# A change to a kernel

A Trainium2 kernel in Tile for eight cores. Each change is traced through the code before it is run; then its result is given, and at the end why.

## The inputs

From the reference program:

~~~python
D_MODEL = 2048
BATCH = 1
SEQ = 256
DEPTH = 1
N_MEM = 256
HEAD_DIM = 128
N_ATTN_HEADS = 8
ATTN_WIDTH = N_ATTN_HEADS * HEAD_DIM
CONV_CH = D_MODEL // 2
MIX_WIDTH = ATTN_WIDTH + CONV_CH
IN_WIDTH = 3 * ATTN_WIDTH + 2 * CONV_CH
CONV_K = 31
MOBA_BLOCK = 256
MOBA_TOPK = 3
Q_CHUNK = 64
N_BUCKETS = 32
MAX_DISTANCE = 2048
N_CROSS_HEADS = 4
CROSS_HEAD_DIM = 128
CROSS_WIDTH = N_CROSS_HEADS * CROSS_HEAD_DIM
D_FF = 4 * D_MODEL
EPS = 1e-6
kernel_name = "hybrid_moba_conformer_xattn_block"
_drawn_inputs = setup_float32
def setup_float32(seed: int = 0) -> dict:
    key = jax.random.key(0)
    ks = jax.random.split(key, 24)
    f32 = jnp.float32
    nrm = lambda k, shape, s: jax.random.normal(k, shape, f32) * s
    gain = lambda k, shape: 1.0 + 0.02 * jax.random.normal(k, shape, f32)
    L = DEPTH
    return {
        "x": jax.random.normal(ks[0], (BATCH, SEQ, D_MODEL), f32),
        "mem": jax.random.normal(ks[1], (BATCH, N_MEM, D_MODEL), f32),
        "g_mix": gain(ks[2], (L, D_MODEL)),
        "w_in": nrm(ks[3], (L, D_MODEL, IN_WIDTH), D_MODEL ** -0.5),
        "conv_w": nrm(ks[4], (L, CONV_K, CONV_CH), CONV_K ** -0.5),
        "conv_b": nrm(ks[5], (L, CONV_CH), 0.02),
        "conv_ln_g": gain(ks[6], (L, CONV_CH)),
        "conv_ln_b": nrm(ks[7], (L, CONV_CH), 0.02),
        "w_out": nrm(ks[8], (L, MIX_WIDTH, D_MODEL), MIX_WIDTH ** -0.5),
        "rel_bias": nrm(ks[9], (N_BUCKETS, N_ATTN_HEADS), 0.5),
        "g_cross": gain(ks[10], (L, D_MODEL)),
        "g_mem": gain(ks[11], (L, D_MODEL)),
        "wq_c": nrm(ks[12], (L, D_MODEL, CROSS_WIDTH), D_MODEL ** -0.5),
        "wk_c": nrm(ks[13], (L, D_MODEL, CROSS_WIDTH), D_MODEL ** -0.5),
        "wv_c": nrm(ks[14], (L, D_MODEL, CROSS_WIDTH), D_MODEL ** -0.5),
        "wo_c": nrm(ks[15], (L, CROSS_WIDTH, D_MODEL), CROSS_WIDTH ** -0.5),
        "g_mlp": gain(ks[16], (L, D_MODEL)),
        "w1": nrm(ks[17], (L, D_MODEL, D_FF), D_MODEL ** -0.5),
        "w2": nrm(ks[18], (L, D_FF, D_MODEL), D_FF ** -0.5),
        "g_final": gain(ks[19], (D_MODEL,)),
    }
def setup_float32(seed=0):
    import zlib
    import numpy as np
    out = dict(_drawn_inputs(seed))
    spreads = {}
    factors = {'g_mix': 5.311,
     'conv_b': 3.026,
     'conv_ln_g': 5.439,
     'conv_ln_b': 6.724,
     'g_cross': 8.0,
     'g_mem': 8.0,
     'g_mlp': 10.147,
     'g_final': 8.443}
    for name, (base, spread) in spreads.items():
        noise = np.random.default_rng([zlib.crc32(name.encode()), seed]).standard_normal(out[name].shape)
        drawn = base * np.exp(spread * noise) if base else spread * noise
        out[name] = __import__('jax').numpy.asarray(drawn.astype(out[name].dtype))
    for name, factor in factors.items():
        out[name] = (out[name] * factor).astype(out[name].dtype)
    return out
def setup_inputs():
    return {k: jnp.asarray(v).astype(jnp.bfloat16) for k, v in setup_float32(0).items()}
~~~

## The kernel

This version passes the check below.

~~~python
import math
import ml_dtypes
import numpy as np
import concourse.bass as bass
from concourse import mybir
BF = mybir.dt.bfloat16
F32 = mybir.dt.float32
HF = mybir.dt.float16
ACT = mybir.ActivationFunctionType
OP = mybir.AluOpType
AX = mybir.AxisListType
GROUPS = [list(range(8))]
CORES = ("core_a", "core_b", "hbm")
EPS = 1e-6
NEG = -1e30
SCALE = 128 ** -0.5
E_ = mybir.EngineType
ENGINES = (E_.PE, E_.Pool, E_.SP, E_.Activation, E_.DVE)
def input_shard_spec():
    return {
        "mem": (None, "hbm", None),
        "g_cross": (None, CORES),
        "g_mlp": (None, CORES),
        "g_final": (CORES,),
        "wq_c": (None, CORES, None),
        "wo_c": (None, None, CORES),
        "conv_w": (None, None, CORES),
        "conv_b": (None, CORES),
        "conv_ln_g": (None, CORES),
        "conv_ln_b": (None, CORES),
        "rel_bias": (None, CORES),
        "wk_c": (None, None, ("core_a", "core_b")),
        "wv_c": (None, None, ("core_a", "core_b")),
        "w1": (None, None, CORES),
        "w2": (None, CORES, None),
    }
def _bucket_onehot():
    n_buckets, max_distance = 32, 2048
    max_exact = n_buckets // 2
    dist = np.arange(256)
    nf = np.maximum(dist, max_exact).astype(np.float32)
    large = max_exact + (
        np.log(nf / np.float32(max_exact)) / np.float32(math.log(max_distance / max_exact))
        * np.float32(n_buckets - max_exact)
    ).astype(np.int32)
    large = np.minimum(large, n_buckets - 1)
    bucket = np.where(dist < max_exact, dist, large)
    onehot = np.zeros((64, 384), np.float32)
    for i in range(384):
        d = 255 - i
        onehot[bucket[d] if d >= 0 else 32, i] = 1.0
    return onehot.astype(ml_dtypes.bfloat16)
def kernel(tc, ins, outs):
    nc = tc.nc
    x, mem, out = ins["x"][0], ins["mem"][0], outs[0][0]
    w_in, w_out = ins["w_in"][0], ins["w_out"][0]
    pid = nc.sync.partition_id()
    onehot_d = nc.inline_tensor(_bucket_onehot(), name="bucket_onehot")
    escr = nc.dram_tensor("bias_row", [1, 384], BF)
    with (
        tc.tile_pool(name="sb", bufs=1) as sb,
        tc.tile_pool(name="psum", bufs=1, space=bass.MemoryType.PSUM) as pp,
    ):
        def T(shape, dt, name, **kw):
            return sb.tile(shape, dt, name=name, **kw)
        free_banks = list(range(8))
        bank_ids, kept = {}, []
        def bank(name, keep=False):
            i = free_banks.pop(0)
            if not keep:
                free_banks.append(i)
            p = pp.tile([128, 512], F32, name=name, tag=f"bank{i}")
            bank_ids[id(p)] = i
            kept.append(p)
            return p
        sync_dep = mybir.DependencyInfo(mybir.DependencyClass.Sync, mybir.DependencyReason.DATA)
        issued = []
        def load(dst, src, after=None, depth=None):
            inst = nc.sync.dma_start(out=dst, in_=src)
            if after is not None:
                tc.add_manual_dep(inst.ins, after.ins.name, sync_dep, reason="issue time")
            if depth is not None and len(issued) >= depth:
                tc.add_manual_dep(inst.ins, issued[-depth].ins.name, sync_dep, reason="queue depth")
            issued.append(inst)
            return inst
        xt = [T([128, 2048], BF, f"xt{t}", tag=f"x{t}") for t in range(2)]
        wA = [T([128, 8, 2, 128], BF, f"wA{i}", tag=f"wA{i}") for i in range(2)]
        wB = [T([128, 8, 3, 128], BF, f"wB{i}") for i in range(2)]
        vec = T([64, 128], BF, "vec")
        vec2 = T([32, 128], BF, "vec2")
        oh = T([64, 384], BF, "oh")
        rb = T([64, 1], BF, "rb")
        gfb = T([128, 256], BF, "gfb")
        gmem = T([128, 16], BF, "gmem")
        xc = T([128, 2, 256], BF, "xc")
        memt = T([128, 2048], BF, "memt", tag="memt")
        wk = T([128, 16, 128], BF, "wk", tag="wk")
        wv = T([128, 16, 128], BF, "wv", tag="wv")
        wo2 = T([128, 2, 2048], BF, "wo2")
        wq = T([128, 2, 512], BF, "wq")
        woc = T([128, 4, 256], BF, "woc")
        w1t = [T([128, 1024], BF, f"w1_{g}") for g in range(16)]
        st_all = T([128, 8, 4], F32, "st_all")
        st1_all = [T([128, 8, 1], F32, f"st1_all{t}") for t in range(2)]
        st2_all = [T([128, 8, 1], F32, f"st2_all{t}") for t in range(2)]
        st3_all = [T([128, 8, 4], F32, f"st3_all{b}") for b in range(2)]
        k_all = T([128, 8, 128], HF, "k_all")
        v_all = T([128, 8, 128], HF, "v_all")
        r2 = [[T([128, 8, 128], HF, f"r2_{t}_{k}") for k in range(2)] for t in range(2)]
        r3 = [T([128, 8, 64], HF, f"r3_{t}") for t in range(2)]
        r7 = [T([128, 8, 64], HF, f"r7_{t}") for t in range(2)]
        r4 = [[T([128, 8, 128], BF, f"r4_{t}_{k}") for k in range(2)] for t in range(2)]
        PIECES = [[128, 128], [128, 96, 32]]
        r5 = [[T([128, 8, n], BF, f"r5_{b}_{i}") for i, n in enumerate(PIECES[b])] for b in range(2)]
        r6 = [T([128, 8, 256], BF, f"r6_{b}") for b in range(2)]
        CW, GM, CB, LG, LB, GC, GP = 0, 31, 0, 1, 2, 3, 5
        warm = T([128, 256], BF, "warm")
        nc.vector.memset(warm[:], 0.0)
        nc.vector.memset(vec2[:], 0.0)
        nc.scalar.dma_start(out=vec[GM : GM + 16, :], in_=ins["g_mix"][0].rearrange("(a b) -> a b", b=128))
        nc.scalar.dma_start(out=vec[0:31, :], in_=ins["conv_w"][0])
        xv = x.rearrange("(t p) d -> p t d", p=128)
        load(xt[0][:], xv[:, 0, :])
        issued.append(nc.scalar.dma_start(out=xt[1][:], in_=xv[:, 1, :]))
        wi = w_in.rearrange("(k p) (s c) -> p k s c", p=128, c=1024)
        def load_in(dst, kg, s_, s0):
            load(dst[kg][:, :, s_, :], wi[:, 8 * kg : 8 * kg + 8, s0 + s_, bass.ds(pid * 128, 128)], depth=4)
        for kg, s_ in ((0, 1), (0, 0), (1, 1)):
            load_in(wA, kg, s_, 3)
            if (kg, s_) == (0, 1):
                nc.sync.dma_start(out=rb[0:32, :], in_=ins["rel_bias"][:, :])
                nc.sync.dma_start(out=oh[:], in_=onehot_d[:, :])
        for h_ in range(2):
            load(wA[1][:, 4 * h_ : 4 * h_ + 4, 0, :], wi[:, 8 + 4 * h_ : 12 + 4 * h_, 3, bass.ds(pid * 128, 128)], depth=4)
        for kg, s_ in ((0, 0), (0, 1), (1, 0), (1, 1)):
            load_in(wB, kg, s_, 0)
        load_in(wB, 0, 2, 0)
        identf = T([128, 128], F32, "identf")
        ident = T([128, 128], BF, "ident")
        identh = T([128, 128], HF, "identh")
        jrev = T([128, 128], BF, "jrev")
        ones_b = T([128, 1], BF, "ones_b")
        mean_b = T([128, 1], BF, "mean_b")
        mhalf = T([128, 2], F32, "mhalf")
        hbuf = T([128, 288], HF, "hbuf")
        nc.vector.memset(rb[32:64, :], NEG)
        nc.gpsimd.memset(mhalf[:], -0.5)
        nc.gpsimd.memset(ident[:], 0.0)
        nc.gpsimd.affine_select(
            out=ident[:], in_=ident[:], compare_op=OP.not_equal, fill=1.0, base=0,
            pattern=[[-1, 128]], channel_multiplier=1,
        )
        nc.gpsimd.memset(jrev[:], 0.0)
        nc.gpsimd.affine_select(
            out=jrev[:], in_=jrev[:], compare_op=OP.not_equal, fill=1.0, base=-127,
            pattern=[[1, 128]], channel_multiplier=1,
        )
        nc.vector.memset(mean_b[:], 1.0 / 1024)
        nc.vector.memset(ones_b[:], 1.0)
        nc.vector.memset(hbuf[:, 0:32], 0.0)
        nc.vector.tensor_copy(identf[:], ident[:])
        nc.vector.tensor_copy(identh[:], ident[:])
        for o_, n_ in ((CB, "conv_b"), (LG, "conv_ln_g"), (LB, "conv_ln_b")):
            nc.gpsimd.dma_start(out=vec2[o_ : o_ + 1, :], in_=ins[n_][:, :])
        for o_, n_ in ((GC, "g_cross"), (GP, "g_mlp")):
            nc.gpsimd.dma_start(out=vec2[o_ : o_ + 2, :], in_=ins[n_][0].rearrange("(a b) -> a b", b=128))
        nc.gpsimd.dma_start(out=gmem[:], in_=ins["g_mem"][0].rearrange("(p k) -> p k", k=16))
        shared = [st_all, *st1_all, *st2_all, *st3_all, k_all, v_all, *r2[0], *r2[1], *r3, *r7, *r4[0], *r4[1], *r5[0], *r5[1], *r6]
        with (
            tc.manual_schedule(engines=set(ENGINES)),
            tc.collective(replica_groups=GROUPS, sems=len(shared) + 3, shared_outs=[b[:] for b in shared]) as cc,
        ):
            sems = iter(cc.sems)
            def gather(dst, src):
                s = next(sems)
                dst = dst if isinstance(dst, bass.AP) else dst[:]
                inc = cc.remote_dma_broadcast_einops(dst, src, remote_sem=s, repeat="R p f -> S p R f")
                cc.wait_inc(s, inc, acquire=[dst])
            def alltoall(dst, src):
                s = next(sems)
                inc = cc.remote_dma_broadcast_einops(dst[:], src, remote_sem=s, rearrange="R P S F -> S P R F")
                cc.wait_inc(s, inc, acquire=[dst[:]])
            mm = nc.tensor.matmul
            head = (nc.tensor.partition_id() // 2) * 2
            psw = bank("keep_warm")
            for i in range(12):
                mm(psw[:, 0:256], lhsT=warm[:, 0:128], rhs=warm[:], start=(i == 0), stop=(i == 11))
            RD = 2048 ** -0.5
            def split16(name, src):
                hl = T([128, 2, src.shape[1]], HF, name)
                nc.vector.tensor_copy(hl[:, 0, :], src)
                nc.vector.tensor_tensor(hl[:, 1, :], src, hl[:, 0, :], op=OP.subtract)
                return hl
            def row_bcast(ps, hl):
                for i in range(hl.shape[2]):
                    for e in range(2):
                        mm(ps[:, 128 * i : 128 * i + 128], lhsT=hl[:, e, i : i + 1].to_broadcast([128, 128]), rhs=identh[:],
                           start=(e == 0), stop=(e == 1))
            def fill(n):
                if n:
                    ps = bank("keep_warm")
                    for i in range(n):
                        mm(ps[:, 0:256], lhsT=ident[:], rhs=wq[:, 0, 0:256], start=(i == 0), stop=(i == n - 1))
            def rstd_of(dst, ms, eps=EPS):
                nc.gpsimd.tensor_scalar(dst, ms, eps, None, op0=OP.add)
                nc.gpsimd.tensor_tensor(dst, dst, mhalf[:, 0 : dst.shape[1]], op=OP.pow)
            xss = T([128, 2], F32, "xss")
            junk = T([128, 2048], BF, "junk")
            for t in range(2):
                nc.scalar.activation(junk[:], xt[t][:], ACT.Square, scale=RD, accum_out=xss[:, t : t + 1])
            xrs = T([128, 2], F32, "xrs")
            gmf = T([128, 16], F32, "gmf")
            xTs = [T([128, 8, 256], HF, f"xT{i}", tag=f"xT{i}") for i in range(2)]
            vt = T([128, 64], F32, "vt")
            vt2 = T([128, 32], F32, "vt2")
            def xt_mm(ps, o, kt, t):
                mm(ps[:, o : o + 128], lhsT=xt[t][:, 128 * kt : 128 * kt + 128], rhs=ident[:], start=True, stop=True)
            def xt_ev4(ps, t, k0):
                nc.vector.tensor_tensor(
                    xTs[0][:, k0 : k0 + 4, 128 * t : 128 * t + 128], ps[:].rearrange("p (k c) -> p k c", k=4),
                    vt[:, GM + k0 : GM + k0 + 4].unsqueeze(2).to_broadcast([128, 4, 128]), op=OP.mult)
            psx0 = [bank("psx0"), bank("psx1")]
            for kt in range(8):
                xt_mm(psx0[kt // 4], 128 * (kt % 4), kt, 0)
            psv = bank("psv")
            mm(psv[:, 0:47], lhsT=vec[0:47, :], rhs=ident[0:47, 0:47], start=True, stop=True)
            nc.vector.tensor_copy(vt[:, 0:47], psv[:, 0:47])
            for i in range(2):
                xt_ev4(psx0[i], 0, 4 * i)
            psx2 = [bank("psx2") for _ in range(4)]
            for kt in range(8, 16):
                xt_mm(psx2[kt // 2 - 4], 256 * (kt % 2), kt, 0)
            psx1 = [bank("psx0"), bank("psx1")]
            for kt in range(8):
                xt_mm(psx1[kt // 4], 128 * (kt % 4), kt, 1)
            for i in range(2):
                xt_ev4(psx1[i], 1, 4 * i)
            for kt in range(8, 16):
                xt_mm(psx2[kt // 2 - 4], 256 * (kt % 2) + 128, kt, 1)
            for i in range(4):
                k0 = 2 * i
                if i < 2:
                    for k in range(2):
                        nc.scalar.activation(xTs[1][:, k0 + k, :], psx2[i][:, 256 * k : 256 * k + 256], ACT.Copy,
                                             scale=vt[:, GM + 8 + k0 + k : GM + 9 + k0 + k])
                else:
                    nc.vector.tensor_tensor(
                        xTs[1][:, k0 : k0 + 2, :], psx2[i][:].rearrange("p (k c) -> p k c", k=2),
                        vt[:, GM + 8 + k0 : GM + 10 + k0].unsqueeze(2).to_broadcast([128, 2, 256]), op=OP.mult)
            rstd_of(xrs[:], xss[:])
            diags = [T([128, 16, 128], BF, f"diag_{i}", tag=f"diag{i}") for i in range(2)]
            PE_TAPS = list(range(25))
            DVE_TAPS = list(range(25, 31))
            def diag(eng, j):
                d_, w_ = diags[j // 16][:, j % 16, :], vt[:, CW + j : CW + j + 1]
                if eng is nc.scalar:
                    nc.scalar.activation(d_, ident[:], ACT.Copy, scale=w_)
                else:
                    eng.tensor_scalar(d_, ident[:], w_, None, op0=OP.mult)
            for j in range(21, 25):
                diag(nc.gpsimd, j)
            for j in range(15, 19):
                diag(nc.scalar, j)
            for j in range(2):
                diag(nc.vector, j)
            xrs2 = split16("xrs2", xrs[:])
            for j in range(2, 12):
                diag(nc.vector, j)
            psA = bank("psA")
            psG = bank("psG")
            psR = bank("psR")
            rbc = T([128, 256], F32, "rbc")
            gt = T([128, 256], F32, "gt")
            val = T([128, 256], F32, "val")
            def cols_a(kg, s, ps, kts=range(8)):
                for kt in kts:
                    mm(ps[:, 0:256], lhsT=wA[kg][:, kt, s, :], rhs=xTs[kg][:, kt, :],
                       start=(kg == 0 and kt == 0), stop=(kg == 1 and kt == 7))
            cols_a(0, 1, psG)
            cols_a(0, 0, psA)
            row_bcast(psR, xrs2)
            nc.scalar.copy(rbc[:], psR[:, 0:256])
            for j in (19, 20):
                diag(nc.scalar, j)
            cols_a(1, 1, psG)
            nc.vector.tensor_tensor(gt[:], psG[:, 0:256], rbc[:], op=OP.mult)
            nc.scalar.activation(gt[:], gt[:], ACT.Tanh, scale=0.5)
            cols_a(1, 0, psA, range(4))
            pse = bank("pse")
            mm(pse[0:1, 0:384], lhsT=rb[:], rhs=oh[:], start=True, stop=True)
            erow = T([1, 384], BF, "erow")
            nc.scalar.copy(erow[:], pse[0:1, 0:384])
            hank = T([128, 256], BF, "hank")
            er = erow[:]
            nc.gpsimd.dma_start(out=hank[:], in_=bass.AP(er.tensor, er.offset, [er.ap[0], [1, 128], [1, 256]]))
            nc.gpsimd.tensor_copy(gmf[:], gmem[:])
            nc.gpsimd.dma_start(out=gfb[:], in_=ins["g_final"][:].unsqueeze(0).to_broadcast([128, 256]))
            psv2 = bank("psv2")
            mm(psv2[:, 0:32], lhsT=vec2[:], rhs=ident[0:32, 0:32], start=True, stop=True)
            for j in range(12, 15):
                diag(nc.vector, j)
            nc.vector.tensor_copy(vt2[:], psv2[:, 0:32])
            cols_a(1, 0, psA, range(4, 8))
            nc.vector.scalar_tensor_tensor(val[:], gt[:], 1.0, rbc[:], op0=OP.add, op1=OP.mult)
            nc.vector.scalar_tensor_tensor(hbuf[:, 32:288], psA[:, 0:256], 0.5, val[:], op0=OP.mult, op1=OP.mult)
            acc = T([128, 256], F32, "acc")
            for i, j in enumerate(DVE_TAPS):
                w_, hs = vt[:, CW + j : CW + j + 1], hbuf[:, 2 + j : 258 + j]
                if i == 0:
                    nc.vector.tensor_scalar(acc[:], hs, w_, vt2[:, CB : CB + 1], op0=OP.mult, op1=OP.add)
                else:
                    nc.vector.scalar_tensor_tensor(acc[:], hs, w_, acc[:], op0=OP.mult, op1=OP.add)
            hvt = T([128, 2], F32, "hvt")
            psQ = bank("psQ")
            psKk = bank("psKk")
            def qk(kg, s):
                for kt in range(8):
                    mm((psQ, psKk)[s][:, 0:256], lhsT=wB[kg][:, kt, s, :], rhs=xTs[kg][:, kt, :],
                       start=(kg == 0 and kt == 0), stop=(kg == 1 and kt == 7))
            psC = bank("psC")
            for i, j in enumerate(PE_TAPS):
                mm(psC[:, 0:256], lhsT=diags[j // 16][:, j % 16, :], rhs=hbuf[:, 2 + j : 258 + j], start=(i == 0), stop=(i == len(PE_TAPS) - 1))
            cT = T([128, 256], HF, "cT")
            cTq = T([128, 256], BF, "cTq")
            e0 = nc.vector.tensor_tensor(cT[:], psC[:, 0:256], acc[:], op=OP.add)
            load_in(wB, 1, 2, 0)
            nc.vector.tensor_tensor(cTq[:], cT[:], cT[:], op=OP.mult)
            mss = T([128, 2], F32, "mss")
            mrs = T([128, 1], F32, "mrs")
            def mem_stat(c):
                nc.scalar.activation(junk[:, 1024 * c : 1024 * c + 1024], memt[:, 1024 * c : 1024 * c + 1024], ACT.Square,
                                     scale=RD, accum_out=mss[:, c : c + 1])
            qk(0, 0)
            pssf = bank("pssf")
            for i in range(2):
                for t in range(2):
                    mm(pssf[:, 2 * i + t : 2 * i + t + 1], lhsT=(cT, cTq)[i][:, 128 * t : 128 * t + 128], rhs=mean_b[:],
                       start=True, stop=True)
            st = T([128, 4], F32, "st")
            e1 = nc.vector.tensor_copy(st[:], pssf[:, 0:4])
            gather(st_all, st[:])
            nc.vector.tensor_scalar(hvt[:], vt2[:, LG : LG + 2], 0.5, None, op0=OP.mult)
            qk(0, 1)
            load(memt[:], mem[:, :], after=e1, depth=3)
            load(wo2[:, 0, :], w_out[bass.ds(pid * 128, 128), :], depth=3)
            load(wo2[:, 1, :], w_out[bass.ds(pid * 128 + 1024, 128), :], depth=3)
            load(wk[:], ins["wk_c"][0].rearrange("(p k) c -> p k c", k=16), depth=3)
            load(wv[:], ins["wv_c"][0].rearrange("(p k) c -> p k c", k=16), depth=3)
            load(xc[:], x.rearrange("(t p) d -> p t d", p=128)[:, :, bass.ds(pid * 256, 256)], depth=4)
            load(wq[:], ins["wq_c"][0].rearrange("(k p) c -> p k c", p=128), depth=5)
            load(woc[:], ins["wo_c"][0].rearrange("(k p) c -> p k c", p=128), depth=5)
            w1v = ins["w1"][0].rearrange("(r k p) c -> p k r c", k=2, p=128)
            def load_w1(g, **kw):
                return load(w1t[g][:], w1v[:, g // 8, g % 8, :], **kw)
            qT = T([128, 256], F32, "qT")
            kT = T([128, 256], F32, "kT")
            vv = T([128, 2, 128], HF, "vv")
            qk(1, 0)
            nc.vector.scalar_tensor_tensor(qT[:], psQ[:, 0:256], SCALE, rbc[:], op0=OP.mult, op1=OP.mult)
            qk(1, 1)
            sts = T([128, 4], F32, "sts")
            lmu = T([128, 2, 2], F32, "lmu")
            var = T([128, 2], F32, "var")
            nc.vector.tensor_reduce(sts[:], st_all[:].rearrange("p r f -> p f r"), axis=AX.X, op=OP.add)
            nc.vector.scalar_tensor_tensor(var[:], sts[:, 0:2], -1.0, sts[:, 0:2], op0=OP.mult, op1=OP.mult)
            nc.vector.tensor_tensor(var[:], sts[:, 2:4], var[:], op=OP.add)
            nc.vector.tensor_scalar(var[:], var[:], 0.0, None, op0=OP.max)
            rstd_of(lmu[:, 0, :], var[:])
            nc.vector.tensor_tensor(kT[:], psKk[:, 0:256], rbc[:], op=OP.mult)
            mix = T([128, 2, 256], HF, "mix")
            pt2 = [T([128, 2, 8, 128], HF, f"pt2_{t}", tag=f"pt2_{t}") for t in range(2)]
            def both(t):
                return slice(128 * t, 128 * t + 128)
            def w_out_mm(t, pws, m, s_):
                for q in range(4):
                    j = 2 * (4 * (m % 2) + q) + m // 2
                    mm(pws[m][:, 128 * q : 128 * q + 128], lhsT=wo2[:, s_, 128 * j : 128 * j + 128], rhs=mix[:, s_, both(t)],
                       start=(s_ == 1 and q == 0), stop=(s_ == 0), skip_group_check=True)
            def conv_rows(t, pws, m0, m1):
                for m in range(m0, m1):
                    w_out_mm(t, pws, m, 1)
            def w_out_ev(t, pws, m):
                h = 4 * (m % 2)
                dst = pt2[t][:, m // 2, h : h + 4, :].rearrange("p s c -> p (s c)")
                return nc.vector.tensor_copy(dst, pws[m][:]) if m % 2 == 0 else nc.scalar.copy(dst, pws[m][:])
            def w_out_send(t, k):
                alltoall(r2[t][k], pt2[t][:, k, :, :])
            psV = [bank("psV0"), bank("psV1")]
            def vcols(t, k0, k1):
                for kt in range(k0, k1):
                    mm(psV[t][:, 0:128], lhsT=xTs[kt // 8][:, kt % 8, 128 * t : 128 * t + 128], rhs=wB[kt // 8][:, kt % 8, 2, :],
                       start=(kt == 0), stop=(kt == 15))
            psS = [bank("psS0"), bank("psS1")]
            mm(psS[1][:, 0:256], lhsT=jrev[:], rhs=hank[:], start=True, stop=False)
            mm(psS[0][:, 0:128], lhsT=jrev[:], rhs=hank[:, 128:256], start=True, stop=False)
            for t in range(2):
                vcols(t, 0, 4)
            mm(psS[1][:, 0:256], lhsT=qT[:, 128:256], rhs=kT[:], start=False, stop=True)
            mm(psS[0][:, 0:128], lhsT=qT[:, 0:128], rhs=kT[:, 0:128], start=False, stop=True)
            nc.vector.tensor_tensor(lmu[:, 1, :], sts[:, 0:2], lmu[:, 0, :], op=OP.mult)
            lmu2 = split16("lmu2", lmu[:].rearrange("p a b -> p (a b)"))
            mem_stat(0)
            psL = bank("psL")
            row_bcast(psL, lmu2)
            smx = T([128, 2], F32, "smx")
            ssum = T([128, 2], F32, "ssum")
            pr = T([128, 2, 256], HF, "pr")
            for b in (1, 0):
                w = 128 * (b + 1)
                nc.vector.tensor_reduce(smx[:, b : b + 1], psS[b][:, 0:w], axis=AX.X, op=OP.max, negate=True)
                nc.scalar.activation(pr[:, b, 0:w], psS[b][:, 0:w], ACT.Exp, bias=smx[:, b : b + 1],
                                     accum_out=ssum[:, b : b + 1])
            vcols(0, 4, 11)
            psT = bank("psT")
            psT2 = bank("psT2")
            mm(psT[:, 128:256], lhsT=pr[:, 1, 0:128], rhs=identh[:], start=True, stop=True)
            mm(psT2[:, 0:128], lhsT=pr[:, 1, 128:256], rhs=identh[:], start=True, stop=True)
            vcols(0, 11, 14)
            mm(psT[:, 0:128], lhsT=pr[:, 0, 0:128], rhs=identh[:], start=True, stop=True)
            vcols(0, 14, 16)
            vcols(1, 4, 16)
            pT = T([128, 384], HF, "pT")
            t2 = T([128, 256], F32, "t2")
            yh = T([128, 256], F32, "yh")
            th = T([128, 256], HF, "th")
            rsb = T([128, 256], F32, "rsb")
            nc.vector.tensor_tensor(t2[:], cT[:], psL[:, 0:256], op=OP.mult)
            nc.vector.tensor_tensor(t2[:], t2[:], psL[:, 256:512], op=OP.subtract)
            nc.scalar.copy(pT[:, 256:384], psT2[:, 0:128])
            nc.scalar.activation(th[:], t2[:], ACT.Tanh, scale=hvt[:, 0:1], bias=hvt[:, 1:2])
            nc.vector.tensor_scalar(yh[:], t2[:], hvt[:, 0:1], hvt[:, 1:2], op0=OP.mult, op1=OP.add)
            nc.vector.reciprocal(ssum[:], ssum[:])
            nc.vector.tensor_copy(pT[:, 0:256], psT[:, 0:256])
            ssum2 = split16("ssum2", ssum[:])
            nc.vector.scalar_tensor_tensor(mix[:, 1, :], th[:], 1.0, yh[:], op0=OP.add, op1=OP.mult)
            psB = bank("psB")
            row_bcast(psB, ssum2)
            nc.scalar.activation(vv[:, 0, :], psV[0][:, 0:128], ACT.Copy, scale=xrs[:, 0:1])
            nc.vector.tensor_scalar(vv[:, 1, :], psV[1][:, 0:128], xrs[:, 1:2], None, op0=OP.mult)
            nc.scalar.copy(rsb[:], psB[:, 0:256])
            pws_first = [bank("psW") for _ in range(4)]
            conv_rows(0, pws_first, 0, 2)
            psO = bank("psO")
            mm(psO[:, 0:256], lhsT=vv[:, 0, :], rhs=pT[:, 0:256], start=True, stop=False, skip_group_check=True)
            mm(psO[:, 128:256], lhsT=vv[:, 1, :], rhs=pT[:, 256:384], start=False, stop=True, skip_group_check=True)
            conv_rows(0, pws_first, 2, 4)
            nc.vector.tensor_tensor(mix[:, 0, :], psO[:, 0:256], rsb[:], op=OP.mult)
            mem_stat(1)
            nc.gpsimd.tensor_tensor(mrs[:], mss[:, 0:1], mss[:, 1:2], op=OP.add)
            rstd_of(mrs[:], mrs[:])
            for m in range(4):
                w_out_mm(0, pws_first, m, 0)
                em = w_out_ev(0, pws_first, m)
                if m % 2 == 1:
                    w_out_send(0, m // 2)
            for g in range(3):
                load_w1(g, after=em)
            mT = T([128, 16, 128], HF, "mT", tag="mT")
            mrb = T([128, 128], F32, "mrb")
            psK = bank("psK", keep=True)
            memk = memt[:].rearrange("p (c k) -> p k c", k=16)
            for k4 in range(4):
                ps = bank("psm")
                for k in range(4):
                    mm(ps[:, 128 * k : 128 * k + 128], lhsT=memk[:, 4 * k4 + k, :], rhs=ident[:], start=True, stop=True)
                if k4 == 0:
                    mm(psK[:, 128:256], lhsT=mrs[:].to_broadcast([128, 128]), rhs=identf[:], start=True, stop=True)
                    nc.scalar.copy(mrb[:], psK[:, 128:256])
                if k4 != 1:
                    nc.vector.tensor_tensor(
                        mT[:, 4 * k4 : 4 * k4 + 4, :], ps[:].rearrange("p (k c) -> p k c", k=4),
                        gmem[:, 4 * k4 : 4 * k4 + 4].unsqueeze(2).to_broadcast([128, 4, 128]), op=OP.mult)
                else:
                    for k in range(4):
                        kt = 4 * k4 + k
                        nc.scalar.activation(mT[:, kt, :], ps[:, 128 * k : 128 * k + 128], ACT.Copy, scale=gmf[:, kt : kt + 1])
            kh = T([128, 128], HF, "kh")
            vh = T([128, 128], HF, "vh")
            psH = [[bank(f"psH0{k}", keep=True) for k in range(2)]]
            h1T = [T([128, 2, 128], F32, f"h1T{t}") for t in range(2)]
            h1g = [T([128, 2, 128], F32, f"h1g{t}") for t in range(2)]
            n2 = [T([128, 2, 128], HF, f"n2_{t}") for t in range(2)]
            sq = [T([128, 2, 128], BF, f"sq_{t}") for t in range(2)]
            pq = [T([128, 8, 64], HF, f"pq_{t}") for t in range(2)]
            st1 = [T([128, 4, 2], F32, f"st1_{t}") for t in range(2)]
            def own_cols(t):
                for k in range(2):
                    mm(psH[t][k][:, 0:128], lhsT=xc[:, t, 128 * k : 128 * k + 128], rhs=ident[:],
                       start=True, stop=False, skip_group_check=True)
            for t in range(2):
                nc.gpsimd.memset(st1[t][:].rearrange("p a b -> p (a b)"), 0.0)
            own_cols(0)
            pwsB = {}
            def second_ln(m):
                pwsB[m] = bank("psW", keep=True)
                w_out_mm(1, pwsB, m, 1)
            def second_mm(k):
                for m in (2 * k, 2 * k + 1):
                    w_out_mm(1, pwsB, m, 0)
            def second_ev(k):
                for m in (2 * k, 2 * k + 1):
                    e = w_out_ev(1, pwsB, m)
                    free_banks.append(bank_ids[id(pwsB[m])])
                w_out_send(1, k)
                return e
            def h1_sum(t, k):
                for r in range(8):
                    mm(psH[t][k][:, 0:128], lhsT=ident[:], rhs=r2[t][k][:, r, :], start=False, stop=(r == 7), skip_group_check=True)
                nc.vector.tensor_scalar(n2[t][:, k, :], psH[t][k][:, 0:128], vt2[:, GC + k : GC + k + 1], None, op0=OP.mult)
                nc.scalar.activation(sq[t][:, k, :], psH[t][k][:, 0:128], ACT.Square, scale=RD * 128 ** 0.5)
            def k_mm(k0, k1):
                for kt in range(k0, k1):
                    mm(psK[:, 0:128], lhsT=wk[:, kt, :], rhs=mT[:, kt, :], start=(kt == 0), stop=(kt == 15))
            def q_mm(t, k, psq=None):
                psq = psq or [bank("psq0"), bank("psq1")]
                for h in range(4):
                    mm(psq[h // 2][:, 128 * (h % 2) : 128 * (h % 2) + 128], lhsT=wq[:, k, 128 * h : 128 * h + 128], rhs=n2[t][:, k, :],
                       start=(k == 0 and h % 2 == 0), stop=(k == 1), skip_group_check=True)
                return psq
            def st_mm(t):
                pst = bank("pst")
                for s_ in range(2):
                    for k in range(2):
                        mm(pst[0:64, s_ : s_ + 1], lhsT=sq[t][:, k, 64 * s_ : 64 * s_ + 64], rhs=ones_b[:],
                           start=(s_ == 0 and k == 0), stop=(k == 1), skip_group_check=True)
                nc.vector.tensor_copy(st1[t][0:64, :, :], pst[0:64, 0:2].unsqueeze(1).to_broadcast([64, 4, 2]))
                alltoall(st1_all[t], st1[t][:].rearrange("p a (b c) -> p (a b) c", c=1))
            def q_ev(t, psq):
                nc.vector.tensor_copy(pq[t][:, 0:4, :].rearrange("p a b -> p (a b)"), psq[0][:, 0:256])
                e = nc.scalar.copy(pq[t][:, 4:8, :].rearrange("p a b -> p (a b)"), psq[1][:, 0:256])
                alltoall(r3[t], pq[t][:])
                for k in range(2):
                    nc.scalar.copy(h1T[t][:, k, :], psH[t][k][:, 0:128])
                    free_banks.append(bank_ids[id(psH[t][k])])
                return e
            def h1g_ev(t):
                nc.vector.tensor_tensor(h1g[t][:], h1T[t][:], vt2[:, GP : GP + 2].unsqueeze(2).to_broadcast([128, 2, 128]), op=OP.mult)
            crs = [T([64, 1], F32, f"crs{t}") for t in range(2)]
            cmx = [T([64, 1], F32, f"cmx{t}") for t in range(2)]
            csm = [T([64, 1], F32, f"csm{t}") for t in range(2)]
            qc = [T([128, 64], HF, f"qc{t}") for t in range(2)]
            cp = [T([64, 256], HF, f"cp{t}") for t in range(2)]
            cpT = [T([128, 2, 64], HF, f"cpT{t}") for t in range(2)]
            rcb = [T([128, 64], F32, f"rcb{t}") for t in range(2)]
            oT = [T([128, 64], HF, f"oT{t}") for t in range(2)]
            def qs_mm(t):
                ps = bank("psqs")
                for r in range(8):
                    mm(ps[:, 0:64], lhsT=ident[:], rhs=r3[t][:, r, :], start=(r == 0), stop=(r == 7))
                return ps
            def qs_ev(t, ps):
                nc.scalar.copy(qc[t][:], ps[:, 0:64])
                crs_ev(t)
            def crs_ev(t):
                nc.vector.tensor_reduce(crs[t][:], st1_all[t][0:64, :, :].rearrange("p r f -> p f r"), axis=AX.X, op=OP.add)
                nc.gpsimd.tensor_scalar(crs[t][:], crs[t][:], 128 * EPS, None, op0=OP.add)
                nc.gpsimd.tensor_tensor(crs[t][:], crs[t][:], mhalf[0:64, 0:1], op=OP.pow)
            def score(t):
                ps = bank("pss")
                mm(ps[0:64, 0:256], lhsT=qc[t][:], rhs=k_all[:, bass.ds(head, 2), :], start=True, stop=True)
                nc.vector.tensor_reduce(cmx[t][:], ps[0:64, 0:256], axis=AX.X, op=OP.max, negate=True)
                nc.vector.tensor_tensor(cmx[t][:], cmx[t][:], crs[t][:], op=OP.mult)
                nc.scalar.activation(cp[t][:], ps[0:64, 0:256], ACT.Exp, scale=crs[t][:], bias=cmx[t][:], accum_out=csm[t][:])
            def p_trans(t):
                if t == 1:
                    nc.vector.reciprocal(csm[t][:], csm[t][:])
                ps = bank("psp")
                for m in range(2):
                    mm(ps[:, 64 * m : 64 * m + 64], lhsT=cp[t][:, 128 * m : 128 * m + 128], rhs=identh[0:64, 0:64], start=True, stop=True)
                psb = bank("psB2")
                mm(psb[:, 0:64], lhsT=csm[t][:].to_broadcast([64, 128]), rhs=identf[0:64, 0:64], start=True, stop=True)
                nc.vector.tensor_copy(cpT[t][:].rearrange("p a b -> p (a b)"), ps[:, 0:128])
                nc.scalar.copy(rcb[t][:], psb[:, 0:64])
            def pv(t):
                ps = bank("pso")
                for m in range(2):
                    mm(ps[:, 0:64], lhsT=v_all[:, bass.ds(head + m, 1), :].rearrange("p a d -> p (a d)"), rhs=cpT[t][:, m, :],
                       start=(m == 0), stop=(m == 1))
                e = nc.vector.tensor_tensor(oT[t][:], ps[:, 0:64], rcb[t][:], op=OP.mult)
                gather(r7[t], oT[t][:])
                return e
            m2 = T([128, 2, 2, 128], BF, "m2")
            sq2 = [T([128, 2, 128], BF, f"sq2_{t}") for t in range(2)]
            h2T = [T([128, 2, 128], HF, f"h2T{t}") for t in range(2)]
            h2k = T([128, 2, 256], F32, "h2k")
            st2 = T([128, 2], F32, "st2")
            def wo_mm(t):
                psc = [bank("psc0", keep=True), bank("psc1", keep=True)]
                for k in range(2):
                    for h in range(4):
                        mm(psc[k][:, 0:128], lhsT=woc[:, h, 128 * k : 128 * k + 128], rhs=r7[t][:, 2 * h : 2 * h + 2, :],
                           start=(h == 0), stop=(h == 3))
                    e = nc.vector.scalar_tensor_tensor(m2[:, t, k, :], psc[k][:, 0:128], vt2[:, GP + k : GP + k + 1], h1g[t][:, k, :],
                                                       op0=OP.mult, op1=OP.add)
                    if t == 1:
                        gather(r4[t][k], m2[:, t, k, :])
                return psc, e
            def h2_ev(t, psc):
                for k in range(2):
                    nc.vector.tensor_tensor(h2T[t][:, k, :], psc[k][:, 0:128], h1T[t][:, k, :], op=OP.add)
                nc.scalar.activation(sq2[t][:], h2T[t][:], ACT.Square, scale=RD)
                free_banks.extend(bank_ids[id(p)] for p in psc)
            def h2_stats(t):
                psh = bank("psh")
                for k in range(2):
                    mm(psh[:, 128 * k : 128 * k + 128], lhsT=h2T[t][:, k, :], rhs=identh[:], start=True, stop=True)
                pst2 = bank("pst2")
                for k in range(2):
                    mm(pst2[:, 0:1], lhsT=sq2[t][:, k, :], rhs=ones_b[:], start=(k == 0), stop=(k == 1))
                nc.scalar.copy(h2k[:, t, :], psh[:, 0:256])
                nc.vector.tensor_copy(st2[:, t : t + 1], pst2[:, 0:1])
                gather(st2_all[t], st2[:, t : t + 1])
            def v_mm(psVm, k0, k1):
                for kt in range(k0, k1):
                    mm(psVm[:, 0:128], lhsT=mT[:, kt, :], rhs=wv[:, kt, :], start=(kt == 0), stop=(kt == 15))
            k_mm(0, 4)
            h1_sum(0, 0)
            k_mm(4, 8)
            h1_sum(0, 1)
            k_mm(8, 12)
            psq0 = q_mm(0, 0)
            q_mm(0, 1, psq0)
            k_mm(12, 16)
            eq0 = q_ev(0, psq0)
            nc.vector.tensor_tensor(kh[:], psK[:, 0:128], mrb[:], op=OP.mult)
            free_banks.append(bank_ids[id(psK)])
            gather(k_all, kh[:])
            load_w1(3, after=eq0)
            psVm = bank("psVm", keep=True)
            v_mm(psVm, 0, 4)
            st_mm(0)
            v_mm(psVm, 4, 16)
            ev = nc.scalar.activation(vh[:], psVm[:, 0:128], ACT.Copy, scale=mrs[:])
            free_banks.append(bank_ids[id(psVm)])
            gather(v_all, vh[:])
            psqs0 = qs_mm(0)
            nc.scalar.copy(qc[0][:], psqs0[:, 0:64])
            crs_ev(0)
            second_ln(0)
            second_ln(1)
            for g in range(4, 6):
                load_w1(g, after=ev)
            score(0)
            second_ln(2)
            second_ln(3)
            second_mm(0)
            second_ev(0)
            second_mm(1)
            nc.vector.reciprocal(csm[0][:], csm[0][:])
            p_trans(0)
            eA = pv(0)
            eB = second_ev(1)
            h1g_ev(0)
            load_w1(6, after=eB)
            psH.append([bank(f"psH1{k}", keep=True) for k in range(2)])
            own_cols(1)
            pscA, e4 = wo_mm(0)
            gather(r4[0][0], m2[:, 0, 0, :])
            h1_sum(1, 0)
            h1_sum(1, 1)
            psq1 = q_mm(1, 0)
            q_mm(1, 1, psq1)
            eq = q_ev(1, psq1)
            load_w1(7, after=e4)
            for g in range(8, 16):
                load_w1(g, after=eq, depth=3)
            w2tags = ["wA0", "wA1", "x0", "x1", "diag0", "diag1", "xT0", "xT1"]
            w2t = [T([128, 2048], BF, f"w2_{g}", tag=w2tags[g]) for g in range(8)]
            h2_ev(0, pscA)
            fT = T([128, 8, 256], BF, "fT", tag="pt2_1")
            def up_r(t, psf, k, r):
                for ft in range(8):
                    mm(psf[ft // 4][:, 128 * (ft % 4) : 128 * (ft % 4) + 128], lhsT=w1t[8 * k + r][:, 128 * ft : 128 * ft + 128],
                       rhs=r4[t][k][:, r, :], start=(k == 0 and r == 0 and ft % 4 == 0), stop=(k == 1 and r == 7), skip_group_check=True)
            def up_ev(t, psf):
                for m in range(2):
                    fr = T([128, 512], F32, f"fr{t}_{m}", tag=("memt", "wv")[m])
                    nc.scalar.activation(fr[:], psf[m][:], ACT.Relu)
                    nc.vector.tensor_tensor(fT[:, 4 * m : 4 * m + 4, both(t)], fr[:].rearrange("p (a b) -> p a b", a=4),
                                            fr[:].rearrange("p (a b) -> p a b", a=4), op=OP.mult)
            psf = [bank(f"psf{m}", keep=True) for m in range(2)]
            def second_st():
                st_mm(1)
                gather(r4[0][1], m2[:, 0, 1, :])
                h1g_ev(1)
            def second_m2():
                psc, e5 = wo_mm(1)
                for g in range(8):
                    load(w2t[g][:], ins["w2"][0][128 * g : 128 * g + 128, :], after=e5, depth=3)
                h2_ev(1, psc)
            after = {
                (0, 0): second_st,
                (0, 4): lambda: h2_stats(0),
                (0, 2): lambda: qs_ev(1, qs_mm(1)),
                (0, 3): lambda: score(1),
                (0, 6): lambda: p_trans(1),
                (0, 7): lambda: pv(1),
                (1, 3): second_m2,
                (1, 6): lambda: h2_stats(1),
            }
            for k in range(2):
                for r in range(8):
                    up_r(0, psf, k, r)
                    after.get((k, r), lambda: None)()
            psg = [bank(f"psg{m}", keep=True) for m in range(2)]
            up_ev(0, psf)
            for k in range(2):
                for r in range(8):
                    up_r(1, psg, k, r)
            up_ev(1, psg)
            free_banks.extend(bank_ids[id(p)] for p in psf + psg)
            s2 = T([128, 2], F32, "s2")
            for t in range(2):
                nc.vector.tensor_reduce(s2[:, t : t + 1], st2_all[t][:].rearrange("p r f -> p f r"), axis=AX.X, op=OP.add)
            nc.vector.tensor_scalar(s2[:], s2[:], EPS, None, op0=OP.add)
            nc.vector.reciprocal(s2[:], s2[:])
            h3 = T([128, 2, 256], F32, "h3")
            fin = T([128, 2, 256], BF, "fin")
            sqj = T([128, 256], BF, "sqj")
            ssq = T([128, 2, 4], F32, "ssq")
            frs = T([128, 2], F32, "frs")
            w2v = [w[:].rearrange("p (s d) -> p s d", s=8) for w in w2t]
            nc.gpsimd.memset(ssq[:].rearrange("p a b -> p (a b)"), 0.0)
            nc.gpsimd.memset(ssq[:, :, 3], EPS / 8)
            def down_banks(b, i):
                n = PIECES[b][i]
                return [bank(f"psy{h}") for h in range(2)], T([128, 8, n], BF, f"pt5_{b}_{i}", **({"tag": "pt2_0"} if (b, i) == (0, 0) else {}))
            def down_one(b, i, d, ft, h):
                n, c0 = PIECES[b][i], sum(PIECES[b][:i])
                mm(d[0][h][:, 0 : 4 * n], lhsT=fT[:, ft, both(b)], rhs=w2v[ft][:, 4 * h : 4 * h + 4, c0 : c0 + n],
                   start=(ft == 0), stop=(ft == 7))
            def down_part(b, i, d, f0, f1):
                for ft in range(f0, f1):
                    for h in range(2):
                        down_one(b, i, d, ft, h)
            def down_mm(b, i):
                d = down_banks(b, i)
                for h in range(2):
                    for ft in range(8):
                        down_one(b, i, d, ft, h)
                return d
            def down_ev(b, i, d, h):
                n = PIECES[b][i]
                pys, pt = d
                dst, srcv = pt[:, 4 * h : 4 * h + 4, :].rearrange("p s d -> p (s d)"), pys[h][:, 0 : 4 * n]
                if h == 0:
                    nc.vector.tensor_copy(dst, srcv)
                else:
                    nc.scalar.copy(dst, srcv)
            def down_send(b, i, d):
                alltoall(r5[b][i], d[1][:])
            def piece_sum(b, i, pe=False):
                n = PIECES[b][i]
                rr = r5[b][i]
                if pe:
                    ps = bank("psz")
                    for r in range(8):
                        mm(ps[:, 0:n], lhsT=ident[:], rhs=rr[:, r, :], start=(r == 0), stop=(r == 7))
                    return ps[:, 0:n]
                ys = T([128, n], F32, f"ys{b}_{i}")
                for c in range(0, n, 64):
                    nc.vector.tensor_reduce(ys[:, c : c + 64], rr[:, :, c : c + 64].rearrange("p r f -> p f r"), axis=AX.X, op=OP.add)
                return ys[:]
            def piece_h3(b, i, y):
                n, c0 = PIECES[b][i], sum(PIECES[b][:i])
                cs = slice(c0, c0 + n)
                nc.vector.scalar_tensor_tensor(h3[:, b, cs], y, s2[:, b : b + 1], h2k[:, b, cs], op0=OP.mult, op1=OP.add)
            def cols_fin(b, i, cs, stats=False):
                nc.scalar.activation(sqj[:, cs], h3[:, b, cs], ACT.Square, scale=RD, accum_out=ssq[:, b, i : i + 1])
                e = nc.vector.tensor_tensor(fin[:, b, cs], h3[:, b, cs], gfb[:, cs], op=OP.mult)
                if stats:
                    gather(st3_all[b], ssq[:, b, :])
                gather(r6[b][:, :, cs], fin[:, b, cs])
                return e
            def block_rstd(b):
                nc.vector.tensor_reduce(frs[:, b : b + 1], st3_all[b][:].rearrange("p r f -> p (r f)"), axis=AX.X, op=OP.add)
                nc.gpsimd.tensor_tensor(frs[:, b : b + 1], frs[:, b : b + 1], mhalf[:, 0:1], op=OP.pow)
            fo = [T([128, 8, 256], BF, f"fo{b}", tag=("mT", "wk")[b]) for b in range(2)]
            def store_part(b, r0, r1, eng, store=True):
                ob = out.rearrange("(b t) (r c) -> b t r c", b=2, c=256)[b]
                f, rs = frs[:, b : b + 1], slice(r0, r1)
                if eng is nc.vector:
                    nc.vector.tensor_scalar(fo[b][:, rs, :], r6[b][:, rs, :], f, None, op0=OP.mult)
                    q = nc.sync
                else:
                    nc.scalar.activation(fo[b][:, rs, :], r6[b][:, rs, :], ACT.Copy, scale=f)
                    q = nc.scalar
                if store:
                    q.dma_start(out=ob[:, rs, :], in_=fo[b][:, rs, :])
            d00, d01 = down_banks(0, 0), down_banks(0, 1)
            down_part(0, 0, d00, 0, 6)
            down_part(0, 1, d01, 0, 4)
            down_part(0, 0, d00, 6, 8)
            for h in range(2):
                down_ev(0, 0, d00, h)
            down_send(0, 0, d00)
            down_part(0, 1, d01, 4, 8)
            y00 = piece_sum(0, 0)
            for h in range(2):
                down_ev(0, 1, d01, h)
            down_send(0, 1, d01)
            piece_h3(0, 0, y00)
            cols_fin(0, 0, slice(0, 128))
            d10 = down_mm(1, 0)
            down_ev(1, 0, d10, 0)
            piece_h3(0, 1, piece_sum(0, 1))
            cols_fin(0, 1, slice(128, 256), stats=True)
            down_ev(1, 0, d10, 1)
            down_send(1, 0, d10)
            d11 = down_mm(1, 1)
            block_rstd(0)
            down_ev(1, 1, d11, 0)
            store_part(0, 0, 8, nc.vector, store=False)
            down_ev(1, 1, d11, 1)
            down_send(1, 1, d11)
            d12 = down_mm(1, 2)
            y10 = piece_sum(1, 0, pe=True)
            down_ev(1, 2, d12, 0)
            down_ev(1, 2, d12, 1)
            down_send(1, 2, d12)
            piece_h3(1, 0, y10)
            cols_fin(1, 0, slice(0, 128))
            piece_h3(1, 1, piece_sum(1, 1, pe=True))
            cols_fin(1, 1, slice(128, 224))
            piece_h3(1, 2, piece_sum(1, 2, pe=True))
            e6 = cols_fin(1, 2, slice(224, 256), stats=True)
            late = nc.sync.dma_start(out=out.rearrange("(b t) (r c) -> b t r c", b=2, c=256)[0], in_=fo[0][:])
            tc.add_manual_dep(late.ins, e6.ins.name, sync_dep, reason="issue time")
            block_rstd(1)
            store_part(1, 0, 3, nc.vector)
            store_part(1, 6, 8, nc.scalar)
            store_part(1, 3, 6, nc.vector)
~~~

## The check

Each version is built for the chip and then run in the instruction-level simulator with its race detector on. The run must end, and the outputs must be finite and agree with the reference within bounds. A version can fail by a data race, a semaphore race, a deadlock, NaN or inf, wrong values, a read of memory that it has not written, or a refusal by the build. The simulator fills memory that was never written with NaN and refuses most reads of bytes that still belong to an earlier tile. Tile gives a tile its slot at its first write; tiles of one tag take their slots in the order in which the code first writes them, while other ready work may be reordered; a deadlock over slots is found when the kernel is built. The race detector takes semaphore waits and drains, with what follows from them, as order. Queue order serves between TensorE's matmuls and transposes, except in the row-tile case below; on another engine it does not order a compute instruction's write after an earlier compute instruction's read, whatever the distance. It also counts as data races, when nothing orders them, two engines on one PSUM bank and 32-partition quadrant, reads included; two matmuls from different row tiles of one tiling mode into one bank and quadrant; and two Pool instructions in which different Q7 cores both read or both write the same 16 partitions, the cores being counted from each operand's start partition. A wait on an engine's compute instruction covers its earlier compute instructions. Most reads of SBUF or PSUM bytes last written under another tensor's name are refused, padding included.

## Change 1, to the kernel above

~~~diff
--- before.py
+++ after.py
@@ -202,8 +202,7 @@
                     for i in range(n):
                         mm(ps[:, 0:256], lhsT=ident[:], rhs=wq[:, 0, 0:256], start=(i == 0), stop=(i == n - 1))
             def rstd_of(dst, ms, eps=EPS):
-                nc.gpsimd.tensor_scalar(dst, ms, eps, None, op0=OP.add)
-                nc.gpsimd.tensor_tensor(dst, dst, mhalf[:, 0 : dst.shape[1]], op=OP.pow)
+                nc.gpsimd.tensor_scalar(dst, ms, eps, -0.5, op0=OP.add, op1=OP.pow)
             xss = T([128, 2], F32, "xss")
             junk = T([128, 2048], BF, "junk")
             for t in range(2):
@@ -553,8 +552,7 @@
                 crs_ev(t)
             def crs_ev(t):
                 nc.vector.tensor_reduce(crs[t][:], st1_all[t][0:64, :, :].rearrange("p r f -> p f r"), axis=AX.X, op=OP.add)
-                nc.gpsimd.tensor_scalar(crs[t][:], crs[t][:], 128 * EPS, None, op0=OP.add)
-                nc.gpsimd.tensor_tensor(crs[t][:], crs[t][:], mhalf[0:64, 0:1], op=OP.pow)
+                nc.gpsimd.tensor_scalar(crs[t][:], crs[t][:], 128 * EPS, -0.5, op0=OP.add, op1=OP.pow)
             def score(t):
                 ps = bank("pss")
                 mm(ps[0:64, 0:256], lhsT=qc[t][:], rhs=k_all[:, bass.ds(head, 2), :], start=True, stop=True)
@@ -641,14 +639,14 @@
             for g in range(4, 6):
                 load_w1(g, after=ev)
             score(0)
+            second_mm(0)
+            second_ev(0)
             second_ln(2)
             second_ln(3)
-            second_mm(0)
-            second_ev(0)
-            second_mm(1)
             nc.vector.reciprocal(csm[0][:], csm[0][:])
             p_trans(0)
             eA = pv(0)
+            second_mm(1)
             eB = second_ev(1)
             h1g_ev(0)
             load_w1(6, after=eB)
@@ -774,7 +772,7 @@
                 return e
             def block_rstd(b):
                 nc.vector.tensor_reduce(frs[:, b : b + 1], st3_all[b][:].rearrange("p r f -> p (r f)"), axis=AX.X, op=OP.add)
-                nc.gpsimd.tensor_tensor(frs[:, b : b + 1], frs[:, b : b + 1], mhalf[:, 0:1], op=OP.pow)
+                nc.gpsimd.tensor_scalar(frs[:, b : b + 1], frs[:, b : b + 1], 0.0, -0.5, op0=OP.add, op1=OP.pow)
             fo = [T([128, 8, 256], BF, f"fo{b}", tag=("mT", "wk")[b]) for b in range(2)]
             def store_part(b, r0, r1, eng, store=True):
                 ob = out.rearrange("(b t) (r c) -> b t r c", b=2, c=256)[b]
~~~

### Trace

1. The diff, hunk by hunk.
- `rstd_of`: two Pool instructions (add `eps`, then `pow` against `mhalf`) become one `nc.gpsimd.tensor_scalar(dst, ms, eps, -0.5, op0=OP.add, op1=OP.pow)`. Buffers: `xrs`, `lmu[:, 0, :]`, `mrs`.
- `crs_ev`: the same fusion on `crs[t]`, 64 partitions, constant `128 * EPS`.
- Main sequence: `second_mm(0)` and `second_ev(0)` move ahead of `second_ln(2)` and `second_ln(3)`; `second_mm(1)` moves behind `pv(0)`. Touches the `pwsB` banks, `pt2[1]`, `r2[1]` and the order of `next(sems)`.
- `block_rstd`: `tensor_tensor` pow becomes `tensor_scalar(..., 0.0, -0.5, op0=OP.add, op1=OP.pow)` on `frs`.

2. Arithmetic of the fusion. `rstd_of` gave (ms + eps)^-0.5 and still does. `crs_ev` gives (sum + 128·EPS)^-0.5 as before. `block_rstd` adds 0.0, which leaves the sum alone. Can a base be negative? `var` is clamped by `op0=OP.max` with 0.0 before `rstd_of`; `xss` and `mss` are sums of squares; `ssq[:, :, 3]` holds EPS/8 on each of eight cores. Every base is positive, so no NaN arises here.

3. Operands. All are F32 in SBUF on Pool, with immediates as fp32 scalars. No PSUM operand appears. Is `pow` as `op1` of a Pool `tensor_scalar` accepted? The passing code runs `pow` on Pool through `tensor_tensor`, and two-op `tensor_scalar` only on Vector. The Trainium skill does not say which ALU operations a Pool `tensor_scalar` takes. Nothing printed forbids it; this remains the residual doubt.

4. Ordering around the fused Pool op. For `mrs`, a Pool add writes partitions 0–127 and the next Pool op reads the same partitions in place. The skill's GPSIMD page gives core k partitions 16k to 16k+15 of every instruction, so no core touches another's share. `crs[t]` starts at partition 0 and covers 64: cores 0–3 on both sides. The wait on the Vector reduce now sits on the single instruction. `mhalf` keeps its memset and loses its readers; no other buffer depended on it.

5. Banks up to the moved lines. After `psO` the list is [0..7]. `psK` keeps 0, the four `psm` use 1–4, `psH0` keeps 5 and 6, `psq` takes 7 and 1. After `q_ev(0)` and the return of 0: [2,3,4,7,1,5,6,0]. `psVm` keeps 2, `pst` takes 3, 2 returns, `psqs` takes 4. `second_ln(0)` keeps 7, `second_ln(1)` keeps 1, `pss` takes 5, leaving [6,0,3,2,4,5].

6. Banks after the move. Now `second_ev(0)` appends 7 and 1: [6,0,3,2,4,5,7,1]. `second_ln(2)` keeps 6, `second_ln(3)` keeps 0: [3,2,4,5,7,1]. Before the change the two pops came first and the appends later, giving the same list. `psp` 3, `psB2` 2, `pso` 4, then 6 and 0 return: [5,7,1,3,2,4,6,0]. All later tags are unchanged.

7. Could a slot wait form a cycle? Bank 6 last held `psH[0][1]`, read for the last time by `nc.scalar.copy(h1T...)` in `q_ev(0)`, far earlier. Bank 0 held `psK`, read by the `kh` multiply and `mrb` copy. Bank 7 goes next to `psH1`, after `second_ev(0)` has read it. No reader of an old tile comes behind the new first write.

8. Accumulation. Each `pwsB[m]` receives `start` at s_=1, q=0, then s_=0. `pwsB[0]` and `pwsB[1]` are written by `second_ln(0)` and `(1)` before `second_mm(0)`; `pwsB[2]` and `[3]` precede `second_mm(1)`. Distinct banks keep one group's clear from another's bits.

9. Semaphores and engine queues. Sends stay in the order `second_ev(0)`, `pv(0)`, `second_ev(1)`, so each `next(sems)` lands on the same buffer, `r2[1][0]`, `r7[0]`, `r2[1][1]`. Vector and Scalar sequences are also unchanged: score, evacuation 0, reciprocal, `p_trans`, `pv`, evacuation 1. Only the TensorE order differs. `pv(0)` waits for `v_all`, gathered earlier on every core, and does not need `second_mm(1)`. `eB` is still defined before `load_w1(6, after=eB)`.

10. Weighing. Bank rotation, semaphores and values come out equal. The riskiest new access is the Pool `tensor_scalar` with `op1=OP.pow`; its partitions and dtypes are sound, and nothing printed makes it illegal. If a failure comes, a build refusal there is likeliest. The forecast is a pass.

Verdict before the run: it passes the check (chance of passing: 77 in 100).

### Result

The version was refused by the build.

~~~text
AssertionError: tensor_scalar on nc.gpsimd: op0=add and op1=pow must each be one of bypass, add, subtract, mult, max, min, is_equal, is_gt, is_ge, is_le, is_lt, the Pool engine's TENSOR_SCALAR op set (neuron-cc: NCC_IXCG966 "Instruction engine check failed (Pool)"; a bit-vector op pair is a Vector-engine-only form there, NCC_IBIR766). not_equal and the bit-vector ops run on nc.vector.tensor_scalar; divide, pow, mod and abs_max on neither engine's tensor_scalar
~~~

## Why change 1 failed

Another version passed the same check. Against the failing version (the hunks that bear on the fault; 6 others are left out):

~~~diff
--- before.py
+++ after.py
@@ -202,7 +218,8 @@
                     for i in range(n):
                         mm(ps[:, 0:256], lhsT=ident[:], rhs=wq[:, 0, 0:256], start=(i == 0), stop=(i == n - 1))
             def rstd_of(dst, ms, eps=EPS):
-                nc.gpsimd.tensor_scalar(dst, ms, eps, -0.5, op0=OP.add, op1=OP.pow)
+                nc.gpsimd.tensor_scalar(dst, ms, eps, None, op0=OP.add)
+                nc.gpsimd.tensor_tensor(dst, dst, mhalf[:, 0 : dst.shape[1]], op=OP.pow)
             xss = T([128, 2], F32, "xss")
             junk = T([128, 2048], BF, "junk")
             for t in range(2):
@@ -552,10 +569,11 @@
                 crs_ev(t)
             def crs_ev(t):
                 nc.vector.tensor_reduce(crs[t][:], st1_all[t][0:64, :, :].rearrange("p r f -> p f r"), axis=AX.X, op=OP.add)
-                nc.gpsimd.tensor_scalar(crs[t][:], crs[t][:], 128 * EPS, -0.5, op0=OP.add, op1=OP.pow)
+                nc.gpsimd.tensor_scalar(crs[t][:], crs[t][:], 128 * EPS, None, op0=OP.add)
+                nc.gpsimd.tensor_tensor(crs[t][:], crs[t][:], mhalf[0:64, 0:1], op=OP.pow)
             def score(t):
                 ps = bank("pss")
-                mm(ps[0:64, 0:256], lhsT=qc[t][:], rhs=k_all[:, bass.ds(head, 2), :], start=True, stop=True)
+                mm(ps[0:64, 0:256], lhsT=qc[t][:], rhs=k_all[:], start=True, stop=True)
                 nc.vector.tensor_reduce(cmx[t][:], ps[0:64, 0:256], axis=AX.X, op=OP.max, negate=True)
                 nc.vector.tensor_tensor(cmx[t][:], cmx[t][:], crs[t][:], op=OP.mult)
                 nc.scalar.activation(cp[t][:], ps[0:64, 0:256], ACT.Exp, scale=crs[t][:], bias=cmx[t][:], accum_out=csm[t][:])
@@ -772,7 +790,7 @@
                 return e
             def block_rstd(b):
                 nc.vector.tensor_reduce(frs[:, b : b + 1], st3_all[b][:].rearrange("p r f -> p (r f)"), axis=AX.X, op=OP.add)
-                nc.gpsimd.tensor_scalar(frs[:, b : b + 1], frs[:, b : b + 1], 0.0, -0.5, op0=OP.add, op1=OP.pow)
+                nc.gpsimd.tensor_tensor(frs[:, b : b + 1], frs[:, b : b + 1], mhalf[:, 0:1], op=OP.pow)
             fo = [T([128, 8, 256], BF, f"fo{b}", tag=("mT", "wk")[b]) for b in range(2)]
             def store_part(b, r0, r1, eng, store=True):
                 ob = out.rearrange("(b t) (r c) -> b t r c", b=2, c=256)[b]
~~~

The deciding rule comes from the message. Each op of an `nc.gpsimd.tensor_scalar` must belong to a fixed list (bypass, add, subtract, mult, max, min and the comparisons from `is_equal` to `is_lt`), and `pow` runs on neither engine's `tensor_scalar`.

Change 1 wrote three such calls with `op0=OP.add, op1=OP.pow`: in `rstd_of`, in `crs_ev` and in `block_rstd`. The first is correct in its arithmetic, (ms + eps)^-0.5, yet the assertion rejects the form as the kernel is built. The message does not name the site. Likely it is `rstd_of(xrs[:], xss[:])`, the first of these calls in code order. The other two have the same op pair and break the same rule.

The repair splits the operation again. In `rstd_of` and `crs_ev` a `tensor_scalar` with only `op0=OP.add` is followed by `nc.gpsimd.tensor_tensor(..., mhalf..., op=OP.pow)`. `block_rstd` goes back to the `tensor_tensor` alone. There `pow` takes its exponent from the tile `mhalf` through a different instruction, which builds and passes. This cures the fault, since the illegal form is gone from all three places.

On a chip. The build refuses this version, so no program exists and nothing reaches a chip.

The trace in hindsight. Step 3 went wrong. It asked the right question, whether `pow` as `op1` of a Pool `tensor_scalar` is accepted, and closed it with "Nothing printed forbids it". It assumed that an ALU operation legal in Pool `tensor_tensor` is legal in Pool `tensor_scalar`; no printed line supports that.

The kernel gave a hint, though no proof: it keeps a tile `mhalf` set to -0.5 whose only use is as the tensor operand of `pow`, and every Pool `tensor_scalar` in it uses just `OP.add` or `OP.mult`. The op list itself stands only in the message. Step 10 named the right place and the right kind of failure, but still ranked a pass first.

The other steps hold on recount: the bank list [3,2,4,5,7,1] after the moved `second_ln` calls, the positive bases, and the unchanged order of the sends. The printed hunks do not show whether the passing version keeps the reordering of `second_ev(0)` and `second_mm(1)`, so the runs shown do not settle that part.

To carry over. When a change folds a `tensor_tensor` operation into a Pool `tensor_scalar`, check each of `op0` and `op1` against that instruction's own op set. `pow` accepted in `tensor_tensor` is not accepted in `tensor_scalar`, and a constant tile kept only as an exponent is a hint of it.
